# A change to a kernel

A Trainium2 kernel in raw Bass. Each change is traced through the code before it is run; then its result is given, and at the end why.

## The inputs

From the reference program:

~~~python
D_MODEL = 1024
BATCH = 1
SEQ = 256
DEPTH = 1
CONV_DIM = D_MODEL
CONV_WIDTH = 3
N_HEADS = 16
HEAD_DIM = 64
ATTN_DIM = N_HEADS * HEAD_DIM
MOBA_BLOCK = 256
TOP_BLOCKS = 3
Q_CHUNK = 32
ROPE_THETA = 10000.0
IN_PROJ_DIM = 3 * CONV_DIM + 3 * ATTN_DIM + 2 * D_MODEL
N_EXPERTS = 32
TOP_K = 4
D_FF = D_MODEL
SWIGLU_LIMIT = 7.0
SWIGLU_ALPHA = 1.702
MOE_BLOCK = 128
EPS = 1e-5
kernel_name = "hybrid_gated_conv_moba_moe_block"
_drawn_inputs = setup_inputs
def setup_inputs(seed: int = 0) -> dict:
    key = jax.random.key(seed)
    ks = jax.random.split(key, 16)
    f32 = jnp.float32
    nrm = lambda k, shape, fan_in: jax.random.normal(k, shape, f32) * (fan_in ** -0.5)
    return {
        "x": jax.random.normal(ks[0], (BATCH, SEQ, D_MODEL), f32),
        "norm_mix_g": 1.0 + 0.02 * jax.random.normal(ks[1], (D_MODEL,), f32),
        "w_in": nrm(ks[2], (D_MODEL, IN_PROJ_DIM), D_MODEL),
        "conv_w": nrm(ks[3], (CONV_WIDTH, CONV_DIM), CONV_WIDTH),
        "w_conv_out": nrm(ks[4], (CONV_DIM, D_MODEL), CONV_DIM),
        "w_attn_out": nrm(ks[5], (ATTN_DIM, D_MODEL), ATTN_DIM),
        "w_out": nrm(ks[6], (D_MODEL, D_MODEL), D_MODEL),
        "norm_ffn_g": 1.0 + 0.02 * jax.random.normal(ks[7], (D_MODEL,), f32),
        "router_w": nrm(ks[8], (D_MODEL, N_EXPERTS), D_MODEL),
        "router_b": 0.01 * jax.random.normal(ks[9], (N_EXPERTS,), f32),
        "w_gate_up": nrm(ks[10], (N_EXPERTS, D_MODEL, 2 * D_FF), D_MODEL),
        "b_gate_up": 0.02 * jax.random.normal(ks[11], (N_EXPERTS, 2 * D_FF), f32),
        "w_down": nrm(ks[12], (N_EXPERTS, D_FF, D_MODEL), D_FF),
        "b_down": 0.02 * jax.random.normal(ks[13], (N_EXPERTS, D_MODEL), f32),
        "norm_final_g": 1.0 + 0.02 * jax.random.normal(ks[14], (D_MODEL,), f32),
    }
def setup_inputs(seed=0):
    import zlib
    import numpy as np
    out = dict(_drawn_inputs(seed))
    spreads = {}
    factors = {'b_gate_up': 5.658, 'b_down': 6.434, 'norm_final_g': 2.879}
    for name, (base, spread) in spreads.items():
        noise = np.random.default_rng([zlib.crc32(name.encode()), seed]).standard_normal(out[name].shape)
        drawn = base * np.exp(spread * noise) if base else spread * noise
        out[name] = __import__('jax').numpy.asarray(drawn.astype(out[name].dtype))
    for name, factor in factors.items():
        out[name] = (out[name] * factor).astype(out[name].dtype)
    return out
~~~

## The kernel

This version passes the check below. Parts that the changes do not touch are left out, as marked.

~~~python
from contextlib import ExitStack
import numpy as np
import concourse.bass as bass
from concourse import mybir
F32 = mybir.dt.float32
F32R = mybir.dt.float32r
I32 = mybir.dt.int32
ALU = mybir.AluOpType
ACT = mybir.ActivationFunctionType
AX_X = mybir.AxisListType.X
P = 128
D = 1024
SEQ = 256
HEADS = 16
HEAD_DIM = 64
EXPERTS = 32
TOP_K = 4
D_FF = 1024
EPS = 1e-5
SWIGLU_LIMIT = 7.0
SWIGLU_ALPHA = 1.702
ROPE_THETA = 10000.0
SCALE = HEAD_DIM ** -0.5
KC = D // P
TT = SEQ // P
HALF = 512
PAIRS = HEADS // 2
COLS = 256
UNIT = KC * COLS
RING = 8
AHEAD = 2
SLOTS = 64
FIRST_SLOT = 0
PASSES = (FIRST_SLOT + SEQ + SLOTS - 1) // SLOTS
MASKED = -3.0e38
BUSY_START, BUSY_LAST, BUSY_STEP, BUSY_TOP, BUSY_SLOTS = 24, 6, 3, 8, 4
ROUTE_STEPS = 2
GROUPS = [("q", 3 * D), ("k", 4 * D), ("v", 5 * D), ("conv_c", D), ("conv_x", 2 * D), ("conv_b", 0),
          ("gate_conv", 6 * D), ("gate_attn", 7 * D)]
PER_GROUP = D // COLS
IN_UNITS = [(g, i, c0 + i * COLS) for g, c0 in GROUPS for i in range(PER_GROUP)]
OUT_UNITS = [(g, i, i * COLS) for g in ("conv_out", "attn_out", "w_out") for i in range(PER_GROUP)]
MIX_UNITS = IN_UNITS + OUT_UNITS
N_MIX = len(MIX_UNITS)
ATTN_FROM = 3 * PER_GROUP
GU_UNITS = KC
DOWN_UNITS = KC // 2
EXPERT_UNITS = GU_UNITS + DOWN_UNITS
LATE = 8
LATE_ORDER = (6, 7, 0, 2, 1, 3, 4, 5)
LATE_FREE = (N_MIX - PER_GROUP,) * 2 + (N_MIX - 1,) * 2 + (N_MIX,) * 4
OWN = 3
FIRST_EXPERTS = 6
PAD = -3.4e38
TAKEN = 3.4e38
BY_ACT = ("q", "k", "v", "conv_c", "gate_conv", "gate_attn")
TABLE = {}
# ... lines 58 to 62 left out
TABLE_COLS = _at
def constants():
    t = np.zeros((P, TABLE_COLS), np.float32)
    def put(name, a):
        lo, hi = TABLE[name]
        t[:, lo:hi] = a
# ... lines 69 to 80 left out
def build(nc, x, table, norm_mix_g, w_in, conv_w, w_conv_out, w_attn_out, w_out, norm_ffn_g, router_w,
          router_b, w_gate_up, b_gate_up, w_down, b_down, norm_final_g, out):
    with ExitStack() as ctx:
        def sb(name, shape, dt=F32):
            return ctx.enter_context(nc.sbuf_tensor(name, shape, dt))
        def sem(name):
            return ctx.enter_context(nc.semaphore(name))
        ring = sb("ring", [P, RING, UNIT])
        with ExitStack() as mixing:
            def early(name, shape):
                return mixing.enter_context(nc.sbuf_tensor(name, shape, F32R))
# ... lines 92 to 134 left out
        def tb(name, lo=0, n=None):
            a, b = TABLE[name]
            return tab[:, a + lo:(b if n is None else a + lo + n)]
        k_feat = area_a[:, :].rearrange("p (j h s) -> p j h s", j=PAIRS, h=2)
        gates = area_a[:, :].rearrange("p (g c s) -> p g c s", g=2, c=KC)
# ... lines 140 to 148 left out
        def part(area, at, n):
            return area[:, at:at + n]
# ... lines 151 to 157 left out
        act_t = part(area_b, 0, HALF).rearrange("p (c s) -> p c s", c=4)
        xg_sb = part(area_b, HALF, HALF)
        xg_t = part(area_b, 2 * HALF, HALF).rearrange("p (c s) -> p c s", c=4)
        onehot = part(area_b, 3 * HALF, TT * SLOTS).rearrange("p (t s) -> p t s", t=TT)
# ... lines 162 to 165 left out
        ps = ctx.enter_context(nc.psum_tensor("ps", [P, 8, HALF], F32))
        GATE, UP, Y0, Y1 = 0, 1, 2, 3
        ACT_T, SCAT_T, XG, XG_T = GATE, UP, Y0, Y1
        LOGITS, LOGITS_T, COUNTS, SPARE_BANK = 7, 0, 1, 6
# ... lines 170 to 192 left out
        weight_zeroed = sem("weight_zeroed")
# ... lines 194 to 213 left out
        routed = sem("routed")
        logit_step = sem("logit_step")
        route_step = sem("route_step")
        dve_done = sem("dve_done")
        act_done = sem("act_done")
        onehot_ready = sem("onehot_ready")
        pick_ready = sem("pick_ready")
        whot_ready = sem("whot_ready")
        gathered = sem("gathered")
        xg_ready = sem("xg_ready")
        xg_flipped = sem("xg_flipped")
        xg_t_ready = sem("xg_t_ready")
# ... lines 226 to 246 left out
        def wait_unit(eng, n):
            eng.wait_ge(slot_in[n % RING], 16 * (n // RING + 1))
        own = (area_d[:, 0:UNIT], q_feat[:].rearrange("p c s -> p (c s)"),
               area_c[:].rearrange("p c s -> p (c s)")[:, 0:UNIT])
        def ring_place(n):
            return ring[:, n % RING, :], slot_in[n % RING], 16 * (n // RING + 1)
        def own_place(i, loads):
            return own[i], own_in[i], 16 * loads
        def late_place(i, loads):
            return ring_late[:, i, :], late_in[i], 16 * loads
        BUFFERS = RING + OWN + LATE
        def first_place(i):
            turn, at = divmod(i, BUFFERS)
            if at < RING:
                return ring_place(N_MIX + turn * RING + at)
            if at < RING + OWN:
                return own_place(at - RING, turn + 1)
            return late_place(LATE_ORDER[at - RING - OWN], turn + 1)
        FIRST_PLACES = [first_place(i) for i in range(FIRST_EXPERTS * EXPERT_UNITS)]
        def place(it, u):
            if isinstance(it, int) and it < FIRST_EXPERTS:
                return FIRST_PLACES[it * EXPERT_UNITS + u]
            buf, landed, value = FIRST_PLACES[(FIRST_EXPERTS - 1) * EXPERT_UNITS + u]
            return buf, landed, it * 16 + (value - 16 * (FIRST_EXPERTS - 1))
        def wait_expert_unit(eng, it, u):
            _, landed, value = place(it, u)
            eng.wait_ge(landed, value)
        def taken(n):
            by_act = MIX_UNITS[n][0] in BY_ACT
            count = sum((m[0] in BY_ACT) == by_act for m in MIX_UNITS[:n + 1])
            return (taken_act if by_act else taken_dve), count
        def expert_passes(eng, start, body, finish, begun=0, end=None):
            start(0)
# ... lines 280 to 284 left out
            with eng.If(count > SLOTS):
                with eng.Fori(1, PASSES) as r:
# ... lines 287 to 289 left out
                    finish(r)
                if end is not None:
                    end()
        @block.sync
        def _(sp):
            mix_dram = {"conv_out": w_conv_out, "attn_out": w_attn_out, "w_out": w_out}
            def load_unit(n):
                name, _, c0 = MIX_UNITS[n]
                src = mix_dram.get(name, w_in)[:, c0:c0 + COLS].rearrange("(k p) n -> p k n", p=P)
                if n >= RING:
                    sp.wait_ge(lo_dve, n - RING + 1)
                    sp.wait_ge(lo_pool, n - RING + 1)
                sp.dma_start(ring[:, n % RING, :].rearrange("p (k n) -> p k n", k=KC), src).then_inc(
                    slot_in[n % RING], 16)
# ... lines 304 to 321 left out
            def load_expert_unit(it, e, u):
                buf, landed, _ = place(it, u)
                if u < GU_UNITS:
                    src = w_gate_up[bass.ds(e, 1), u * P:(u + 1) * P, :].rearrange("e p n -> (e p) n")
                else:
                    src = w_down[bass.ds(e, 1), :, :].rearrange(
                        "e (h c p) n -> c p (e h) n", h=2, c=DOWN_UNITS)[u - GU_UNITS]
                    buf = buf.rearrange("p (h n) -> p h n", h=2)
                sp.dma_start(buf, src).then_inc(landed, 16)
            def start(r):
                if not isinstance(r, int):
                    return
                def load_first(i):
                    load_expert_unit(i // EXPERT_UNITS, i // EXPERT_UNITS, i % EXPERT_UNITS)
# ... lines 336 to 340 left out
                def load_late(j):
                    sp.wait_ge(unit_used, LATE_FREE[j])
                    load_first(RING + OWN + j)
# ... lines 344 to 362 left out
            def body(r, e):
                it = r * EXPERTS + e
                for u in range(EXPERT_UNITS):
                    sp.wait_ge(unit_used, it * EXPERT_UNITS + (N_MIX + u + 1 - EXPERT_UNITS))
                    load_expert_unit(it, e, u)
            def finish(r):
                for q in range(2 * TT):
                    t, n = q // 2, q % 2
                    cols = slice(n * HALF, (n + 1) * HALF)
                    sp.wait_ge(final_ready, r * (2 * TT) + (q + 1))
                    sp.dma_start(out[t * P:(t + 1) * P, cols], final[:, t, cols]).then_inc(stored, 16)
            def end():
                sp.wait_ge(stored, PASSES * 2 * TT * 16)
# ... lines 376 to 379 left out
            def lo_half(n):
                pool.wait_ge(hi_done, n + 1)
                pool.tensor_tensor(w_lo[:, n % AHEAD, UNIT // 2:], ring[:, n % RING, UNIT // 2:],
                                   w_hi[:, n % AHEAD, UNIT // 2:].bitcast(F32), ALU.subtract).then_inc(lo_pool, 1)
# ... lines 384 to 392 left out
                    lo_half(n + AHEAD)
                if n == N_MIX - PER_GROUP:
                    pool.wait_ge(*taken(n - 1))
                    pool.memset(b_dn, 0.0).then_inc(bias_zeroed, 1)
                if name == "conv_b":
                    pool.wait_ge(b_hi_ready, i + 1)
                    two = slice(2 * i, 2 * i + 2)
                    pool.tensor_tensor(b_lo[:, two, :], conv[:, two, :], b_hi[:, two, :].bitcast(F32),
                                       ALU.subtract).then_inc(b_lo_ready, 1)
                if n == len(IN_UNITS) - 1:
                    pool.wait_ge(a_hi_ready, KC + 1)
                    pool.tensor_tensor(a_lo[:], q_feat[:], a_hi[:].bitcast(F32), ALU.subtract).then_inc(a_lo_ready, 1)
        @block.tensor
        def _(pe):
            def keep_busy(count, operand=tb("ident")):
                for _ in range(count):
                    pe.matmul(ps[:, SPARE_BANK, 0:P], operand, operand, start=True, stop=True)
            def flip_x(c):
                for t in range(TT):
                    mm = pe.transpose(ps[:, c, t * P:(t + 1) * P], n_tok[:, t, c * P:(c + 1) * P], tb("ident"))
                mm.then_inc(x_flipped, 1)
            def flip(i):
                for c in range(2 * i, 2 * i + 2):
                    for t in range(TT):
                        at = (c % 2) * SEQ + t * P
                        mm = pe.transpose(ps[:, 2 + c // 2, at:at + P], n_tok[:, t, c * P:(c + 1) * P], tb("ident"))
                mm.then_inc(flipped, 1)
            def part_logits(i):
                pe.wait_ge(feat_ready, i + 1)
                for k in range(2 * i, 2 * i + 2):
                    rows = slice((k % 4) * EXPERTS, (k % 4 + 1) * EXPERTS)
                    mm = pe.matmul(ps[rows, LOGITS, 0:SEQ], r_w[:, k, :], n_feat[:, k, :], start=(k < 4),
                                   stop=(k >= 4), skip_group_check=True)
                return mm
            def project(n):
                name, i, _ = MIX_UNITS[n]
                bank = n % 2
                w_parts = [w[:, n % AHEAD, :].rearrange("p (k n) -> p k n", k=KC) for w in (w_hi, w_lo)]
                x_parts = (b_hi, b_lo) if name in ("conv_out", "w_out") else (a_hi, a_lo)
                pe.wait_ge(lo_dve, n + 1)
                if n >= 2:
                    pe.wait_ge(*taken(n - 2))
                for k in range(KC):
                    if name == "w_out" and i == 0 and k % 2 == 0:
                        pe.wait_ge(b_lo_ready, 5 + k // 2)
                    if n == 0:
                        pe.wait_ge(x_lo_ready, k + 1)
                    if k == KC // 2:
                        pe.wait_ge(lo_pool, n + 1)
                    for m in range(2):
                        for wp, xp in ((0, 0), (0, 1), (1, 0)):
                            w, src = w_parts[wp], x_parts[xp]
                            if name in ("v", "w_out"):
                                left_op, right_op = src[:, k, m * P:(m + 1) * P], w[:, k, :]
                            else:
                                left_op, right_op = w[:, k, m * P:(m + 1) * P], src[:, k, :]
                            mm = pe.matmul(ps[:, bank, m * COLS:(m + 1) * COLS], left_op, right_op,
                                           start=(k + m + wp + xp == 0), stop=(k == KC - 1 and wp == 1),
                                           skip_group_check=True)
                mm.then_inc(unit_used, 1)
            def score(j):
                pe.wait_ge(roped, PER_GROUP + j // 2 + 1)
                if j >= 1:
                    pe.wait_ge(exp_done, j)
                pe.matmul(ps[:, 2, 0:SEQ].rearrange("p (h s) -> p h s", h=2), q_feat[:, j, 0:P],
                          k_feat[:, j, :, 0:P], start=True, stop=True)
                mm = pe.matmul(ps[:, 3, :].rearrange("p (h s) -> p h s", h=2), q_feat[:, j, P:SEQ],
                               k_feat[:, j, :, :], start=True, stop=True)
                mm.then_inc(scored, 1)
            def flip_prob(j):
                pe.wait_ge(prob_ready, j + 1)
                if j >= 1:
                    pe.wait_ge(prob_t_ready, j)
                for h in range(2):
                    for b in range(3):
                        mm = pe.transpose(ps[:, 4 + h, b * P:(b + 1) * P], prob[:, h, b * P:(b + 1) * P],
                                          tb("ident"))
                mm.then_inc(prob_flipped, 1)
            def attend(j):
                pe.wait_ge(prob_t_ready, j + 1)
                if j == 0:
                    pe.wait_ge(*taken(ATTN_FROM - 1))
                else:
                    pe.wait_ge(attn_taken, j)
                for kt in range(2):
                    for h in range(2):
                        v = n_tok[:, kt, j * P + h * HEAD_DIM:j * P + (h + 1) * HEAD_DIM]
                        lo = kt * P
                        mm = pe.matmul(ps[h * HEAD_DIM:(h + 1) * HEAD_DIM, 6, lo:SEQ], v,
                                       prob_t[:, h, 2 * lo:2 * lo + SEQ - lo], start=(kt == 0), stop=(kt == 1),
                                       skip_group_check=True)
                mm.then_inc(attended, 1)
            pe.wait_ge(weight_zeroed, 1)
            keep_busy(BUSY_START, weight_t[:, 0:P])
            pe.wait_ge(ident_in, 16)
            pe.wait_ge(normed, 1)
            for c in range(KC):
                flip_x(c)
            for n in range(N_MIX):
                if MIX_UNITS[n][0] == "attn_out" and MIX_UNITS[n][1] == 0:
                    pe.wait_ge(a_lo_ready, 1)
                if MIX_UNITS[n][0] == "conv_out" and MIX_UNITS[n][1] == 0:
                    pe.wait_ge(b_lo_ready, 4)
                project(n)
                if n == N_MIX - 1:
                    pe.wait_ge(small_in, 16 * 4)
                if MIX_UNITS[n][0] == "w_out" and MIX_UNITS[n][1] >= 1:
                    i = MIX_UNITS[n][1] - 1
                    if i >= 1:
                        part_logits(i - 1)
                    pe.wait_ge(hg_ready, i + 1)
                    flip(i)
                s = n - ATTN_FROM
                if 0 <= s < PAIRS:
                    score(s)
                if 1 <= s < PAIRS + 1:
                    flip_prob(s - 1)
                if 2 <= s < PAIRS + 2:
                    attend(s - 2)
            pe.wait_ge(table_in, 16)
            keep_busy(BUSY_LAST)
            part_logits(2)
            pe.wait_ge(hg_ready, 4)
            flip(3)
            keep_busy(BUSY_STEP)
            part_logits(3).then_inc(routed, 1)
            keep_busy(BUSY_STEP)
            pe.wait_ge(logit_step, 1)
            for t in range(TT):
                mm = pe.transpose(ps[:, LOGITS_T, t * P:(t + 1) * P], logit_f[:, t * P:(t + 1) * P], tb("ident"))
            mm.then_inc(routed, 1)
            keep_busy(BUSY_TOP)
            pe.wait_ge(route_step, 1)
            pe.matmul(ps[:, COUNTS, 0:TT * EXPERTS], tb("before"), chosen[:].rearrange("p t e -> p (t e)"),
                      start=True, stop=False)
            pe.matmul(ps[:, COUNTS, EXPERTS:TT * EXPERTS], tb("ones"), chosen[:, 0, :],
                      start=False, stop=True).then_inc(routed, 1)
            for t in range(TT):
                mm = pe.matmul(ps[:, LOGITS, 0:EXPERTS], tb("ones"), chosen[:, t, :],
                               start=(t == 0), stop=(t == TT - 1))
            mm.then_inc(routed, 1)
            keep_busy(BUSY_SLOTS)
            def flip_weights():
                pe.wait_ge(weighted, 1)
                for t in range(TT):
                    mm = pe.transpose(ps[0:EXPERTS, XG, t * P:(t + 1) * P], weight[:, t, :], tb("ident"))
                    if t == 0:
                        mm.then_inc(scat_flipped, 1)
                mm.then_inc(routed, 1)
            def start_result():
                pe.wait_ge(logit_step, 3)
                for t in range(TT):
                    for n in range(2):
                        pe.matmul(ps[:, 4 + 2 * t + n, :], weight_t[:, t * P:(t + 1) * P],
                                  b_dn[:, n * HALF:(n + 1) * HALF], start=True, stop=True)
            def gather(g, busy):
                pe.wait_ge(onehot_ready, g)
                if not (isinstance(busy, int) and busy == 0):
                    pe.wait_ge(y0_ready, busy)
                for t in range(TT):
                    for n in range(2):
                        mm = pe.matmul(ps[n * SLOTS:(n + 1) * SLOTS, XG, :], onehot[:, t, :],
                                       n_tok[:, t, n * HALF:(n + 1) * HALF], start=(t == 0), stop=(t == TT - 1),
                                       skip_group_check=True)
                mm.then_inc(gathered, 1)
            def flip_gathered(g, busy):
                if isinstance(g, int) and g == 1:
                    keep_busy(BUSY_STEP)
                pe.wait_ge(xg_ready, g)
                if not (isinstance(busy, int) and busy == 0):
                    pe.wait_ge(y1_ready, busy)
                for c in range(4):
                    mm = pe.transpose(ps[:, XG_T, c * P:(c + 1) * P], xg_sb[:, c * P:(c + 1) * P], tb("ident"))
                mm.then_inc(xg_flipped, 1)
            def scatter(t, n, restart=False):
                return pe.matmul(ps[:, 4 + 2 * t + n, :], scat_sb[:, t, :], y_sb[:, n, :],
                                 start=restart, stop=True, skip_group_check=True)
            def start(r):
                g = r * (EXPERTS + 1) + 1
                gather(g, r * EXPERTS)
                flip_gathered(g, r * EXPERTS)
                if isinstance(r, int):
                    pe.wait_ge(bias_in, 16 * 5)
                    for e in range(FIRST_EXPERTS - 1):
                        if e == 0:
                            keep_busy(BUSY_STEP)
                        body(0, e)
                else:
                    for t in range(TT):
                        for n in range(2):
                            scatter(t, n, restart=True)
            def body(r, e):
                it = r * EXPERTS + e
                g = r * (EXPERTS + 1) + e + 1
                pe.wait_ge(pick_ready, g)
                pe.wait_ge(act_t_ready, it + 1)
                if not (isinstance(it, int) and it == 0):
                    pe.wait_ge(scat_ready, it)
                for b in range(2):
                    for h in range(2):
                        pe.matmul(ps[h * SLOTS:(h + 1) * SLOTS, GATE + b, :], pick[:, 2 * b + h, :], b_gu,
                                  start=True, stop=False, skip_group_check=True)
                pe.wait_ge(xg_t_ready, g)
                for k in range(GU_UNITS):
                    wait_expert_unit(pe, it, k)
                    for b in range(2):
                        for h in range(2):
                            lo = b * D_FF + h * HALF
                            mm = pe.matmul(ps[h * SLOTS:(h + 1) * SLOTS, GATE + b, :],
                                           xg_t[:, k % 4, (k // 4) * SLOTS:(k // 4 + 1) * SLOTS],
                                           place(it, k)[0][:, lo:lo + HALF],
                                           start=False, stop=(k == GU_UNITS - 1), skip_group_check=True)
                    mm.then_inc(unit_used, 1)
                    if isinstance(it, int) and it == 0 and k == 0:
                        flip_weights()
                first_expert = isinstance(it, int) and it == 0
                if first_expert:
                    start_result()
                gather(g + 1, it)
                if not first_expert:
                    scatter_waits(it)
                    for n in range(2):
                        scatter(0, n)
                flip_gathered(g + 1, it)
                pe.wait_ge(act_ready, it + 1)
                for c in range(4):
                    mm = pe.transpose(ps[:, ACT_T, c * P:(c + 1) * P], act_sb[:, c * P:(c + 1) * P], tb("ident"))
                mm.then_inc(act_flipped, 1)
                if not first_expert:
                    for n in range(2):
                        scatter(1, n)
                pe.wait_ge(whot_ready, it + 1)
                for t in range(TT):
                    mm = pe.transpose(ps[:, SCAT_T, t * P:(t + 1) * P], whot[:, t, :], tb("ident"))
                mm.then_inc(scat_flipped, 1)
                pe.wait_ge(act_t_ready, it + 2)
                pe.wait_ge(xg_t_ready, g + 1)
                for j in range(DOWN_UNITS):
                    wait_expert_unit(pe, it, GU_UNITS + j)
                    for n in range(2):
                        for h in range(2):
                            lo = h * D + n * HALF
                            mm = pe.matmul(ps[h * SLOTS:(h + 1) * SLOTS, Y0 + n, :],
                                           act_t[:, j, h * SLOTS:(h + 1) * SLOTS],
                                           place(it, GU_UNITS + j)[0][:, lo:lo + HALF],
                                           start=(j == 0), stop=(j == DOWN_UNITS - 1), skip_group_check=True)
                    mm.then_inc(unit_used, 1)
            def scatter_waits(n):
                pe.wait_ge(y0_ready, n)
                pe.wait_ge(y1_ready, n)
                pe.wait_ge(scat_ready, n)
            def finish(r):
                scatter_waits((r + 1) * EXPERTS)
                for t in range(TT):
                    for n in range(2):
                        scatter(t, n).then_inc(scattered, 1)
            expert_passes(pe, start, body, finish, begun=FIRST_EXPERTS - 1)
        @block.scalar
        def _(act):
            def load_root_table():
                act.wait_ge(ones_ready, 1)
                act.activation(spare[:, 1:2], spare[:, 0:1], ACT.Sqrt)
            def squares(t):
                act.activation(square, h_tok[:, t, :], ACT.Square,
                               accum_out=stat[:, t:t + 1]).then_inc(squared, 1)
            def hi(n):
                wait_unit(act, n)
                if n >= AHEAD:
                    act.wait_ge(unit_used, n - AHEAD + 1)
                act.copy(w_hi[:, n % AHEAD, :], ring[:, n % RING, :]).then_inc(hi_done, 1)
            def root(n):
                act.wait_ge(meaned, n)
                act.activation(stat[:, 4:4 + TT], stat[:, 2:2 + TT], ACT.Sqrt).then_inc(rooted, 1)
            def take(n):
                name, i, _ = MIX_UNITS[n]
                act.wait_ge(unit_used, n + 1)
                src = ps[:, n % 2, :].rearrange("p (m s) -> p m s", m=2)
                if name in ("q", "k"):
                    if n >= 1:
                        act.wait_ge(roped, n)
                    act.copy(z_raw, src)
                    for a in range(4):
                        b = a ^ 1
                        last = act.copy(z_swap[32 * a:32 * a + 32, :, :], src[32 * b:32 * b + 32, :, :])
                    last.then_inc(taken_act, 1)
                elif name == "v":
                    act.copy(n_tok[:, :, i * COLS:(i + 1) * COLS], src).then_inc(taken_act, 1)
                elif name == "conv_c":
                    act.copy(conv[:, 2 * i:2 * i + 2, :], src).then_inc(taken_act, 1)
                else:
                    g = ("gate_conv", "gate_attn").index(name)
                    act.activation(gates[:, g, 2 * i:2 * i + 2, :], src, ACT.Sigmoid).then_inc(taken_act, 1)
            def exps(j):
                act.wait_ge(max_ready, j + 1)
                if j >= 1:
                    act.wait_ge(prob_flipped, j)
                for q in range(2):
                    for h in range(2):
                        i = 2 * q + h
                        lo, n = (0, P) if q == 0 else (P, SEQ)
                        last = act.activation(prob[:, h, lo:lo + n], ps[:, 2 + q, h * n:(h + 1) * n], ACT.Exp,
                                              bias=neg_max[:, i:i + 1], scale=SCALE,
                                              accum_out=row_sum[:, i:i + 1])
                last.then_inc(exp_done, 1)
            def take_prob_t(j):
                act.wait_ge(prob_flipped, j + 1)
                if j >= 1:
                    act.wait_ge(attended, j)
                act.copy(prob_t, ps[:, 4:6, 0:3 * P]).then_inc(prob_t_ready, 1)
            load_root_table()
            act.wait_ge(x_in[0], 16)
            squares(0)
            root(1)
            act.wait_ge(gain_in, 16)
            wait_unit(act, 0)
            for half in range(2):
                cols = slice(half * (UNIT // 2), (half + 1) * (UNIT // 2))
                act.copy(w_hi[:, 0, cols], ring[:, 0, cols]).then_inc(hi_first if half == 0 else hi_done, 1)
            for c in range(KC):
                act.wait_ge(x_flipped, c + 1)
                act.activation(a_hi[:, c, :], ps[:, c, 0:SEQ], ACT.Copy,
                               scale=g_mix[:, c:c + 1]).then_inc(a_hi_ready, 1)
            hi(1)
            for n in range(N_MIX):
                name, i, _ = MIX_UNITS[n]
                two = slice(2 * i, 2 * i + 2)
                if n + AHEAD < N_MIX:
                    hi(n + AHEAD)
                if name in BY_ACT:
                    take(n)
                if name == "conv_b":
                    act.wait_ge(*taken(n))
                    act.copy(b_hi[:, two, :], conv[:, two, :]).then_inc(b_hi_ready, 1)
                if n == len(IN_UNITS) - 1:
                    act.wait_ge(attn_taken, PAIRS)
                    act.copy(a_hi[:], q_feat[:]).then_inc(a_hi_ready, 1)
                    load_root_table()
                if name == "attn_out":
                    act.wait_ge(*taken(n))
                    act.copy(b_hi[:, two, :], merged[:, two, :]).then_inc(b_hi_ready, 1)
                if name == "w_out" and i >= 1:
                    act.wait_ge(flipped, i)
                    act.copy(n_feat[:, 2 * i - 2:2 * i, :].rearrange("p c s -> p (c s)"),
                             ps[:, 1 + i, :]).then_inc(feat_ready, 1)
                if name == "w_out":
                    act.wait_ge(*taken(n))
                    for t in range(TT):
                        at = (i * TT + t) * COLS
                        act.activation(area_a[:, at:at + COLS], h_tok[:, t, i * COLS:(i + 1) * COLS], ACT.Square,
                                       accum_out=part_sum[:, t, i:i + 1]).then_inc(squared, 1)
                s = n - ATTN_FROM
                if 0 <= s < PAIRS:
                    exps(s)
                if 1 <= s < PAIRS + 1:
                    take_prob_t(s - 1)
            root(2)
            act.wait_ge(routed, 1)
            act.copy(logit_f[:], ps[:, LOGITS, 0:SEQ]).then_inc(logit_step, 1)
            act.wait_ge(route_step, 1)
            for t in range(TT):
                last = act.activation(weight[:, t, :], logit[:, t, 0:EXPERTS], ACT.Exp, bias=top0[:, t:t + 1])
            last.then_inc(logit_step, 1)
            def start(r):
                g = r * (EXPERTS + 1) + 1
                act.wait_ge(gathered, g)
                act.copy(xg_sb, ps[:, XG, :]).then_inc(xg_ready, 1)
                act.wait_ge(xg_flipped, g)
                act.copy(xg_t, ps[:, XG_T, :].rearrange("p (c s) -> p c s", c=4)).then_inc(xg_t_ready, 1)
                if isinstance(r, int):
                    act.wait_ge(routed, 5)
                    act.wait_ge(weight_zeroed, 1)
                    act.copy(weight_t[0:EXPERTS, :], ps[0:EXPERTS, XG, 0:SEQ]).then_inc(logit_step, 1)
            def body(r, e):
                it = r * EXPERTS + e
                g = r * (EXPERTS + 1) + e + 1
                act.wait_ge(gate_ready, it + 1)
                act.activation(sig_sb, gate_sb, ACT.Sigmoid, scale=SWIGLU_ALPHA).then_inc(sig_ready, 1)
                act.wait_ge(gathered, g + 1)
                act.copy(xg_sb, ps[:, XG, :]).then_inc(xg_ready, 1)
                act.wait_ge(xg_flipped, g + 1)
                act.copy(xg_t, ps[:, XG_T, :].rearrange("p (c s) -> p c s", c=4)).then_inc(xg_t_ready, 1)
                act.wait_ge(act_flipped, it + 1)
                act.copy(act_t, ps[:, ACT_T, :].rearrange("p (c s) -> p c s", c=4)).then_inc(act_t_ready, 1)
                act.wait_ge(scat_flipped, it + 2)
                act.copy(scat_sb, ps[:, SCAT_T, 0:SEQ].rearrange("p (t s) -> p t s", t=TT)).then_inc(scat_ready, 1)
                act.wait_ge(unit_used, it * EXPERT_UNITS + (N_MIX + EXPERT_UNITS))
                act.copy(y_sb[:, 0, :], ps[:, Y0, :]).then_inc(y0_ready, 1)
            def finish(r):
                load_root_table()
                for t in range(TT):
                    for n in range(2):
                        act.wait_ge(summed, r * (2 * TT) + (2 * t + n + 1))
                        cols = slice(n * HALF, (n + 1) * HALF)
                        act.activation(final[:, t, cols], h_tok[:, t, cols], ACT.Square,
                                       accum_out=half_sum[:, t, n:n + 1]).then_inc(final_squared, 1)
                    act.wait_ge(final_meaned, r * TT + (t + 1))
                    act.activation(stat[:, 4 + t:5 + t], stat[:, 2 + t:3 + t], ACT.Sqrt).then_inc(final_rooted, 1)
            expert_passes(act, start, body, finish)
        @block.vector
        def _(dve):
            done = [0]
            def link(ins):
                done[0] += 1
                ins.then_inc(dve_done, 1)
                dve.wait_ge(dve_done, done[0])
            def mean(src):
                dve.tensor_scalar(stat[:, 2:2 + TT], src, 1.0 / D, EPS, ALU.mult, ALU.add).then_inc(meaned, 1)
            def lo_half(n):
                dve.wait_ge(*((hi_first, 1) if n == 0 else (hi_done, n + 1)))
                dve.tensor_tensor(w_lo[:, n % AHEAD, 0:UNIT // 2], ring[:, n % RING, 0:UNIT // 2],
                                  w_hi[:, n % AHEAD, 0:UNIT // 2].bitcast(F32), ALU.subtract).then_inc(lo_dve, 1)
            def inv_root(n, to):
                dve.wait_ge(rooted, n)
                link(dve.reciprocal(to, stat[:, 4:4 + TT]))
            def pairs(n):
                return ps[:, n % 2, :].rearrange("p (m s) -> p m s", m=2)
            def rope(n):
                name, i, _ = MIX_UNITS[n]
                dve.wait_ge(*taken(n))
                for t, name2 in ((z_raw, "cos"), (z_swap, "sin")):
                    last = dve.tensor_tensor(t, t, tb(name2).unsqueeze(1).to_broadcast([P, 2, SEQ]), ALU.mult)
                link(last)
                if name == "q":
                    dve.tensor_tensor(q_feat[:, 2 * i:2 * i + 2, :], z_raw, z_swap, ALU.add).then_inc(roped, 1)
                else:
                    for h in range(2):
                        rows = slice(h * HEAD_DIM, (h + 1) * HEAD_DIM)
                        last = dve.tensor_tensor(k_feat[rows, 2 * i:2 * i + 2, h, :], z_raw[rows], z_swap[rows],
                                                 ALU.add)
                    last.then_inc(roped, 1)
            def take(n):
                name, i, _ = MIX_UNITS[n]
                dve.wait_ge(unit_used, n + 1)
                two = slice(2 * i, 2 * i + 2)
                if name == "conv_x":
                    dve.wait_ge(*taken(4 * PER_GROUP - 1))
                    ins = dve.tensor_tensor(area_c[:, two, 2:SEQ + 2], pairs(n), conv[:, two, :], ALU.mult)
                    ins.then_inc(taken_dve, 1)
                elif name == "conv_b":
                    dve.tensor_tensor(conv[:, two, :], pairs(n), conv[:, two, :], ALU.mult).then_inc(taken_dve, 1)
                elif name == "conv_out":
                    if i == 0:
                        dve.wait_ge(*taken(len(IN_UNITS) - 1))
                    dve.tensor_tensor(merged[:, two, :], pairs(n), gates[:, 0, two, :], ALU.mult).then_inc(taken_dve, 1)
                elif name == "attn_out":
                    link(dve.tensor_tensor(conv[:, two, :], pairs(n), gates[:, 1, two, :], ALU.mult))
                    dve.tensor_tensor(merged[:, two, :], merged[:, two, :], conv[:, two, :], ALU.add).then_inc(taken_dve, 1)
                else:
                    cols = slice(i * COLS, (i + 1) * COLS)
                    dve.tensor_tensor(h_tok[:, :, cols], h_tok[:, :, cols], pairs(n), ALU.add).then_inc(taken_dve, 1)
            def convolve(n):
                i = MIX_UNITS[n][1]
                dve.wait_ge(*taken(n))
                for step in range(3):
                    for m in range(2 * i, 2 * i + 2):
                        tap = 2 - step
                        tmp, src, gain = conv_tmp[:, m % 2, :], area_c[:, m, tap:tap + SEQ], taps[:, m, tap:tap + 1]
                        if step == 0:
                            last = dve.tensor_scalar(tmp, src, gain, None, ALU.mult)
                        else:
                            last = dve.scalar_tensor_tensor(out=tmp if step == 1 else conv[:, m, :], in0=src,
                                                            scalar=gain, in1=tmp, op0=ALU.mult, op1=ALU.add)
                    link(last)
            def maxima(j):
                dve.wait_ge(scored, j + 1)
                for q in range(2):
                    n = P * (q + 1)
                    diag = ps[:, 2 + q, 0:2 * n].rearrange("p (h s) -> p h s", h=2)[:, :, n - P:n]
                    last = dve.tensor_tensor(diag, diag, tb("causal").unsqueeze(1).to_broadcast([P, 2, P]), ALU.add)
                link(last)
                for q in range(2):
                    n = P * (q + 1)
                    last = dve.tensor_reduce(row_max[:, 2 * q:2 * q + 2],
                                             ps[:, 2 + q, 0:2 * n].rearrange("p (h s) -> p h s", h=2), AX_X, ALU.max)
                link(last)
                dve.tensor_scalar(neg_max[:], row_max[:], -SCALE, None, ALU.mult).then_inc(max_ready, 1)
            def normalise(j):
                dve.wait_ge(exp_done, j + 1)
                link(dve.reciprocal(row_inv[:], row_sum[:]))
                for q in range(2):
                    for h in range(2):
                        i = 2 * q + h
                        lo, hi = (0, P) if q == 0 else (P, 3 * P)
                        last = dve.tensor_scalar(prob[:, h, lo:hi], prob[:, h, lo:hi], row_inv[:, i:i + 1], None,
                                                 ALU.mult)
                last.then_inc(prob_ready, 1)
            def take_attn(j):
                dve.wait_ge(attended, j + 1)
                dve.tensor_copy(q_feat[:, j, :], ps[:, 6, 0:SEQ]).then_inc(attn_taken, 1)
            dve.memset(spare[:, 0:1], 1.0).then_inc(ones_ready, 1)
            dve.wait_ge(x_in[1], 16)
            dve.tensor_tensor_reduce(area_b[:, D:2 * D], h_tok[:, 1, :], h_tok[:, 1, :], 1.0, 0.0, ALU.mult,
                                     ALU.add, stat[:, 1:2]).then_inc(squared_dve, 1)
            dve.wait_ge(squared_dve, 1)
            dve.wait_ge(squared, 1)
            mean(stat[:, 0:TT])
            inv_root(1, stat[:, 6:6 + TT])
            for t in range(TT):
                last = dve.tensor_scalar(n_tok[:, t, :], h_tok[:, t, :], stat[:, 6 + t:7 + t], None, ALU.mult)
            last.then_inc(normed, 1)
            lo_half(0)
            dve.wait_ge(gain_in, 16)
            for c in range(KC):
                dve.wait_ge(a_hi_ready, c + 1)
                dve.scalar_tensor_tensor(out=a_lo[:, c, :], in0=ps[:, c, 0:SEQ], scalar=g_mix[:, c:c + 1],
                                         in1=a_hi[:, c, :].bitcast(F32), op0=ALU.mult,
                                         op1=ALU.subtract).then_inc(x_lo_ready, 1)
            lo_half(1)
            dve.wait_ge(zeroed, 2)
            dve.wait_ge(table_in, 16)
            dve.wait_ge(small_in, 16 * 4)
            for n in range(N_MIX):
                name, i, _ = MIX_UNITS[n]
                s = n - ATTN_FROM
                if name not in BY_ACT:
                    take(n)
                if 0 <= s < PAIRS:
                    maxima(s)
                if n + AHEAD < N_MIX:
                    lo_half(n + AHEAD)
                if name == "w_out":
                    dve.wait_ge(*taken(n))
                    cols = slice(i * COLS, (i + 1) * COLS)
                    dve.tensor_tensor(n_tok[:, :, cols], h_tok[:, :, cols],
                                      g_ffn[:, cols].unsqueeze(1).to_broadcast([P, TT, COLS]),
                                      ALU.mult).then_inc(hg_ready, 1)
                if name in ("q", "k"):
                    rope(n)
                if name == "conv_x":
# ... lines 922 to 961 left out
            def count_most():
                dve.wait_ge(routed, 4)
                link(dve.tensor_reduce(most[:], ps[:, LOGITS, 0:EXPERTS], AX_X, ALU.max))
                dve.tensor_scalar(most_i[:], most[:], float(FIRST_SLOT), None, ALU.add).then_inc(route_step, 1)
                dve.wait_ge(route_step, ROUTE_STEPS)
            def weigh():
                shape = [P, TT, EXPERTS]
                dve.wait_ge(logit_step, 2)
                link(dve.tensor_tensor(weight[:], weight[:], chosen[:], ALU.mult))
                link(dve.tensor_reduce(top[:], weight[:], AX_X, ALU.add))
                link(dve.reciprocal(first[:], top[:]))
                dve.tensor_tensor(weight[:], weight[:], first[:].unsqueeze(2).to_broadcast(shape),
                                  ALU.mult).then_inc(weighted, 1)
                dve.wait_ge(weighted, 1)
            def next_tokens(e):
                for t in range(TT):
                    last = dve.tensor_scalar(onehot[:, t, :], tb("slot", 0, SLOTS), slot_of[:, t, bass.ds(e, 1)],
                                             inv_h[:, t:t + 1], ALU.is_equal, ALU.mult)
                last.then_inc(onehot_ready, 1)
            def pick_bias(e):
                for q in range(4):
                    column = tab[:, bass.ds(e + (TABLE["ident"][0] + q * EXPERTS), 1)]
                    last = dve.tensor_copy(pick[:, q, :], column.to_broadcast([P, SLOTS]))
                last.then_inc(pick_ready, 1)
            def start(r):
                if not isinstance(r, int):
                    dve.wait_ge(gathered, r * (EXPERTS + 1))
                    dve.wait_ge(stored, r * (2 * TT * 16))
                    dve.wait_ge(scattered, r * (2 * TT))
# ... lines 991 to 994 left out
                pick_bias(0)
                if isinstance(r, int):
                    count_most()
                    weigh()
            def body(r, e):
                it = r * EXPERTS + e
                g = r * (EXPERTS + 1) + e + 1
                dve.wait_ge(gathered, g)
                next_tokens(e + 1)
                dve.wait_ge(scat_flipped, it + 1)
                for t in range(TT):
                    last = dve.tensor_scalar(whot[:, t, :], tb("slot"), slot_of[:, t, bass.ds(e, 1)],
                                             weight[:, t, bass.ds(e, 1)], ALU.is_equal, ALU.mult)
                last.then_inc(whot_ready, 1)
                dve.wait_ge(unit_used, it * EXPERT_UNITS + (N_MIX + GU_UNITS))
                dve.tensor_scalar(gate_sb, ps[:, GATE, :], SWIGLU_LIMIT, None, ALU.min).then_inc(gate_ready, 1)
                dve.tensor_scalar(up_sb, ps[:, UP, :], SWIGLU_LIMIT, -SWIGLU_LIMIT, ALU.min, ALU.max).then_inc(
                    up_ready, 1)
                pick_bias(e + 1)
                dve.wait_ge(gate_ready, it + 1)
                dve.wait_ge(up_ready, it * 2 + 1)
                dve.scalar_tensor_tensor(out=up_sb, in0=up_sb, scalar=1.0, in1=gate_sb, op0=ALU.add,
                                         op1=ALU.mult).then_inc(up_ready, 1)
                dve.wait_ge(up_ready, it * 2 + 2)
                dve.wait_ge(sig_ready, it + 1)
                dve.tensor_tensor(act_sb, up_sb, sig_sb, ALU.mult).then_inc(act_ready, 1)
                dve.wait_ge(unit_used, it * EXPERT_UNITS + (N_MIX + EXPERT_UNITS))
                dve.tensor_copy(y_sb[:, 1, :], ps[:, Y1, :]).then_inc(y1_ready, 1)
            def finish(r):
                def add(t, n):
                    cols = slice(n * HALF, (n + 1) * HALF)
                    dve.wait_ge(scattered, r * (2 * TT) + (2 * t + n + 1))
                    dve.tensor_tensor(h_tok[:, t, cols], h_tok[:, t, cols], ps[:, 4 + 2 * t + n, :],
                                      ALU.add).then_inc(summed, 1)
                def final_mean(t):
                    dve.wait_ge(final_squared, r * (2 * TT) + 2 * (t + 1))
                    dve.tensor_tensor(stat[:, t:t + 1], half_sum[:, t, 0:1], half_sum[:, t, 1:2],
                                      ALU.add).then_inc(final_summed, 1)
                    dve.wait_ge(final_summed, r * TT + (t + 1))
                    dve.tensor_scalar(stat[:, 2 + t:3 + t], stat[:, t:t + 1], 1.0 / D, EPS, ALU.mult,
                                      ALU.add).then_inc(final_meaned, 1)
                def final_root(t):
                    dve.wait_ge(final_rooted, r * TT + (t + 1))
                    dve.reciprocal(stat[:, 6 + t:7 + t], stat[:, 4 + t:5 + t]).then_inc(final_step, 1)
                    dve.wait_ge(final_step, r * TT + (t + 1))
                def final_norm(t, n):
                    cols = slice(n * HALF, (n + 1) * HALF)
                    dve.scalar_tensor_tensor(out=final[:, t, cols], in0=h_tok[:, t, cols],
                                             scalar=stat[:, 6 + t:7 + t], in1=g_fin[:, cols], op0=ALU.mult,
                                             op1=ALU.mult).then_inc(final_ready, 1)
# ... lines 1045 to 1059 left out
def kernel(**inputs):
# ... lines 1061 to 1082 left out
    args = [nc.dram_tensor(f"in_{n}", v.shape, mybir.dt.from_np(v.dtype), kind="ExternalInput").ap()
            for n, v in arrays.items()]
    args.append(nc.dram_tensor("out_hidden", (SEQ, D), F32, kind="ExternalOutput").ap())
# ... lines 1086 to 1089 left out
~~~

## The check

Each version is built for the chip and then run in the instruction-level simulator with its race detector on. The run must end, and the outputs must be finite and agree with the reference within bounds. A version can fail by a data race, a semaphore race, a deadlock, NaN or inf, wrong values, a read of memory that it has not written, or a refusal by the build. The simulator fills memory that was never written with NaN and refuses most reads of bytes that still belong to an earlier tile.

## Change 1, to the kernel above

~~~diff
--- before.py
+++ after.py
@@ -584,6 +584,7 @@
             def body(r, e):
                 it = r * EXPERTS + e
                 g = r * (EXPERTS + 1) + e + 1
+                first_expert = isinstance(it, int) and it == 0
                 pe.wait_ge(pick_ready, g)
                 pe.wait_ge(act_t_ready, it + 1)
                 if not (isinstance(it, int) and it == 0):
@@ -603,17 +604,17 @@
                                            place(it, k)[0][:, lo:lo + HALF],
                                            start=False, stop=(k == GU_UNITS - 1), skip_group_check=True)
                     mm.then_inc(unit_used, 1)
-                    if isinstance(it, int) and it == 0 and k == 0:
+                    if k == 0 and first_expert:
                         flip_weights()
-                first_expert = isinstance(it, int) and it == 0
+                    if k == GU_UNITS // 2:
+                        gather(g + 1, it)
+                flip_gathered(g + 1, it)
                 if first_expert:
                     start_result()
-                gather(g + 1, it)
-                if not first_expert:
+                else:
                     scatter_waits(it)
                     for n in range(2):
                         scatter(0, n)
-                flip_gathered(g + 1, it)
                 pe.wait_ge(act_ready, it + 1)
                 for c in range(4):
                     mm = pe.transpose(ps[:, ACT_T, c * P:(c + 1) * P], act_sb[:, c * P:(c + 1) * P], tb("ident"))
@@ -765,10 +766,10 @@
             def body(r, e):
                 it = r * EXPERTS + e
                 g = r * (EXPERTS + 1) + e + 1
+                act.wait_ge(gathered, g + 1)
+                act.copy(xg_sb, ps[:, XG, :]).then_inc(xg_ready, 1)
                 act.wait_ge(gate_ready, it + 1)
                 act.activation(sig_sb, gate_sb, ACT.Sigmoid, scale=SWIGLU_ALPHA).then_inc(sig_ready, 1)
-                act.wait_ge(gathered, g + 1)
-                act.copy(xg_sb, ps[:, XG, :]).then_inc(xg_ready, 1)
                 act.wait_ge(xg_flipped, g + 1)
                 act.copy(xg_t, ps[:, XG_T, :].rearrange("p (c s) -> p c s", c=4)).then_inc(xg_t_ready, 1)
                 act.wait_ge(act_flipped, it + 1)
~~~

### Trace

1. The hunks in order.
   - PE `body`: `first_expert` is computed at the top.
   - PE k loop: `gather(g + 1, it)` (bank XG = Y0 = 2, `onehot`, `n_tok`, `gathered`) moves from after the loop and `start_result` to just after k = 4.
   - PE after the loop: `flip_gathered(g + 1, it)` (bank XG_T = 3, `xg_sb`, `xg_flipped`) moves ahead of `start_result` and `scatter`.
   - ACT `body`: the wait on `gathered` and the copy of bank 2 to `xg_sb` move ahead of the `sig_sb` activation.

2. First, `first_expert`. It uses the same expression and is defined before its new uses, so a runtime `it` still gives False. The operands of `gather` and its three waits are unchanged; only its position differs.

3. Can the moved gather deadlock? For it = 5, g = 6, PE at k = 4 waits for `onehot_ready` 7 and `y0_ready` 5. DVE reaches 7 after `dve.wait_ge(gathered, g)` with 6, before its wait on `unit_used`. ACT produced `y0_ready` 5 at the end of body 4. ACT then waits for `gathered` 7, which needs neither `gate_ready` nor `sig_ready`. PE next waits for `xg_ready` 7, which ACT gives without needing any later PE work. No cycle appears, and e = 31 follows the same chain with `gathered` 33r + 33.

4. Could the early gather harm live data in a later expert? Bank 2 last held Y0, and `pe.wait_ge(y0_ready, busy)` with busy = it covers ACT's read. Bank 3 held Y1, covered by `y1_ready` it. The open gate/up groups sit in banks 0 and 1, so the gather's `start=True` in bank 2 does not clear their bits; the Trainium skill's PSUM page limits that clearing to the written bank and quadrants.

5. Buffers `xg_sb` and `xg_t`: ACT rewrites `xg_sb` after its earlier wait on `xg_flipped` g, so the previous transposes have finished. It rewrites `xg_t` after `xg_flipped` g + 1, which PE posts after all eight k steps. TensorE matmuls complete in program order, so the reads of `xg_t` are over. `onehot` is rewritten only after `gathered` of its last reader. These are ordered.

6. Now it = 0, where bank 2 has another user. At k = 0, `flip_weights` transposes `weight` into `ps[0:EXPERTS, XG, t * P:(t + 1) * P]`, partitions 0 to 31, columns 0 to 255 of bank 2, and `routed` goes from 4 to 5. ACT in `start` does `act.wait_ge(routed, 5)` and copies `ps[0:EXPERTS, XG, 0:SEQ]` to `weight_t`, posting the third `logit_step`.

7. What kept the next gather behind that read? Previously `start_result` ran first, with `pe.wait_ge(logit_step, 3)`. Now PE goes k = 0, `flip_weights`, k = 1 to 4, `gather(2, 0)`, and `start_result` comes only after the loop. Inside `gather(2, 0)` the waits are `onehot_ready` 2 only, since `busy` is the integer 0 and the `y0_ready` wait is skipped.

8. Does `onehot_ready` 2 carry ACT's read? DVE's `body(0, 0)` waits for `gathered` 1, then runs `next_tokens(1)`. Before that, `weigh` waited for `logit_step` 2, which is the Exp step. Neither follows the third increment. `xg_t_ready` 1 is posted by ACT before the `weight_t` copy, so it does not help either.

9. Could a weight-unit wait between k = 1 and k = 4 carry it? `wait_expert_unit` for those places waits on `slot_in`, posted by SP loads into the ring. The printed load waits name `unit_used`, `lo_dve` and `lo_pool`; none includes `logit_step`. Parts of SP's `start` are left out, so nothing more is claimed of them. Printed code gives no link from ACT's copy to PE's gather.

10. The overlap is concrete: the gather's n = 0 matmul writes `ps[0:64, 2, :]`, containing partitions 0 to 31 and columns 0 to 255. ACT may be reading them still. The result could be token data copied as routing weights, and the PSUM page makes TensorE writing while ScalarE reads one bank and quadrant a collision.

11. Next, `start_result` after `flip_gathered`: it writes banks 4 to 7, retains its wait on `logit_step` 3, and does not touch banks 2 or 3. That wait arrives too late for bank 2. ACT can still reach 3, since its copy needs only `routed` 5 and `weight_zeroed`, so there is no hang.

12. Weighing: later experts are ordered by `y0_ready` and `y1_ready`, and no cycle or illegal operand was found. In the first expert, PE's write of bank 2 has lost its only ordering after ACT's read of the flipped weights. The missing order exists on every schedule, whereas wrong values need an unlucky one, so a data race on PSUM bank 2 is forecast as the first failure.

Verdict before the run: it fails with a data race (chance of passing: 4 in 100).

### Result

The version failed with a data race.

~~~text
PsumBankConflict: PSUM bank conflict (core 0): PE WRITE(ps) and the earlier Activation READ(ps) both use PSUM bank 2, partitions 0-31, and nothing orders them: the earlier instruction is Activation instruction #180 and engine PE is only synchronized with Activation instructions through #179.
Prior Instruction I-4382 : ACT TensorCopy wait:S[weight_zeroed]>=1 out=[dt.float32@weight_t_set:[[256, 32], [1, 256]]] in=[dt.float32@ps_set+1024:[[4096, 32], [1, 256]]]  update:S[logit_step]++1
Current Instruction I-3271 :  PE Matmult wait:S[onehot_ready]>=2 out=[dt.float32@ps_set+1024:[[4096, 64], [1, 512]]] in=[dt.float32@n_tok_set:[[2048, 128], [1, 512]], dt.float32@area_b_set+1536:[[2048, 128], [1, 64]]] start_tensor_calc=True stop_tensor_calc=False tile_size=(128, 64) tile_position=(0, 0) 
~~~

## Trying a fix

Steps 6 to 10 found this: Activation #180 (I-4382) is the `weight_t` copy from bank 2, and I-3271 is `gather(2, 0)`, waiting only for `onehot_ready` 2. The gather needs `logit_step` 3 first; waiting there spares the earlier k steps.

~~~diff
--- before.py
+++ after.py
@@ -608,4 +608,6 @@
                         flip_weights()
                     if k == GU_UNITS // 2:
+                        if first_expert:
+                            pe.wait_ge(logit_step, 3)
                         gather(g + 1, it)
                 flip_gathered(g + 1, it)
~~~

The third `logit_step` is posted on completion of the copy, so bank 2 is free before the gather. That copy needs `routed` 5, given at k = 0, `weight_zeroed` and the earlier start work, so no cycle arises. Bank 3 is covered by `xg_t_ready` 1, and later experts by `y0_ready` and `y1_ready`. The remaining risk is an alias in the left-out buffer lines that the early copy to `xg_sb` exposes; it seems small. Chance of passing: 92 in 100.

The patched version passed the check.

The run confirms that the wait on `logit_step` 3 removes the bank 2 conflict and exposes no further fault; the left-out buffer lines that the forecast guessed at caused none. The patched version was not run on a chip. The patch cures the fault and keeps all three moves: the early gather, the moved flip and ACT's early copy to `xg_sb`. It gives up the freedom of the first expert's k = 5 to 7 matmuls to run before ACT's `weight_t` copy ends.

## Why change 1 failed

The rule that decides the case is in the message and in the Trainium skill's PSUM page: accesses by two engines to one bank and quadrant must be ordered. Before the change, `start_result()` stood ahead of the gather, so its `pe.wait_ge(logit_step, 3)` protected bank 2 as well as `weight_t`.

On a chip (not run) nothing prevents overlap; the page says colliding accesses raise an error and reads return wrong data, and a late ACT read could also take gathered tokens. Whether timing makes them meet in a given run is unknown.

The trace in hindsight. The forecast before the first run was right, and for the right cause. Steps 6 to 8 decided it: the gather passed `pe.wait_ge(logit_step, 3)`, and `onehot_ready` 2 follows only `logit_step` 2.

Step 2 is false in "its three waits": `gather` has two, on `onehot_ready` and, unless `busy` is the integer 0, on `y0_ready`. Step 7 names both correctly.

Step 9 stopped short at left-out lines of SP's `start`; the message settles that doubt, since PE was synchronised with ACT only through #179. The later-expert ordering of steps 3 to 5 and the absence of a hang in step 11 are supported by the patched version, which keeps the early gather and the moved flip; that is a simulator result only.

To carry over. When a matmul group is moved earlier past a helper call, check which waits inside that helper also protected the group's PSUM bank. Check the first trip separately where a `busy == 0` case skips the usual bank wait and another user has borrowed the bank.
